# A change to a kernel

A Trainium2 kernel in raw Bass. Each change is traced through the code before it is run; then its result is given, and at the end why.

## The inputs

From the reference program:

~~~python
D_MODEL = 1024
BATCH = 1
SEQ = 256
DEPTH = 1
DEC_BATCH = 8
DEC_SEQ = 8
PAST_LEN = 2048
PAGE_SIZE = 128
D_MIX = D_MODEL
H_A = 4
DK_A = D_MIX // 2 // H_A
DV_A = D_MIX // 2 // H_A
H_B = 4
DV_B = D_MIX // 2 // H_B
DK_B = DV_B // 2
CONV_W = 4
CONV_CH = H_A * (2 * DK_A + DV_A)
CHUNK = 64
N_EXPERTS = 32
TOP_K = 4
D_FF = D_MODEL
SWIGLU_LIMIT = 7.0
SWIGLU_ALPHA = 1.702
MOE_BLOCK = 128
PLE_DIM = 256
EPS = 1e-6
NEG = -1e30
SPLITS = (CONV_CH, H_A * DV_A, H_A, H_A,
          H_B * DK_B, H_B * DK_B, H_B * DV_B, H_B * DV_B, H_B, H_B)
IN_W = sum(SPLITS)
kernel_name = "hymba_gdn_mlstm_moe_ple_step"
~~~

The reference program's inputs, by name, type and shape:

~~~text
x_prompt: float32 [1, 256, 1024]
x_sample: float32 [8, 8, 1024]
p_prompt: float32 [1, 1, 256, 256]
p_sample: float32 [1, 8, 8, 256]
state_conv: float32 [1, 8, 3, 1536]
state_gdn: float32 [1, 8, 4, 128, 128]
state_mlstm_c: float32 [1, 8, 4, 64, 128]
state_mlstm_n: float32 [1, 8, 4, 64]
state_mlstm_m: float32 [1, 8, 4]
norm_attn_g: float32 [1, 1024]
w_in: float32 [1, 1024, 3600]
conv_w: float32 [1, 4, 1536]
gdn_a_log: float32 [1, 4]
gdn_dt_bias: float32 [1, 4]
gdn_norm_g: float32 [1, 128]
mlstm_i_bias: float32 [1, 4]
mlstm_f_bias: float32 [1, 4]
mlstm_norm_g: float32 [1, 512]
w_out: float32 [1, 1024, 1024]
norm_moe_g: float32 [1, 1024]
router_w: float32 [1, 1024, 32]
router_b: float32 [1, 32]
expert_w_gu: float32 [1, 32, 1024, 2048]
expert_b_gu: float32 [1, 32, 2048]
expert_w_down: float32 [1, 32, 1024, 1024]
expert_b_down: float32 [1, 32, 1024]
norm_ple_g: float32 [1, 1024]
ple_gate_w: float32 [1, 1024, 1024]
ple_w: float32 [1, 256, 1024]
final_norm_g: float32 [1024]
~~~

## The kernel

This version passes the check below. Parts that the changes do not touch are left out, as marked.

~~~python
from contextlib import ExitStack
import concourse.bass as bass
from concourse import mybir
F32 = mybir.dt.float32
I32 = mybir.dt.int32
F32R = mybir.dt.float32r
ALU = mybir.AluOpType
ACT = mybir.ActivationFunctionType
AX = mybir.AxisListType.X
P = 128
D = 1024
KD = D // P
FF = 1024
H = 4
DK = 128
# ... lines 16 to 18 left out
NSEQ = 8
LS = 8
TP = 256
NTOK = TP + NSEQ * LS
# ... lines 23 to 40 left out
XCS = CW - 1 + LS
XC = XCW + NSEQ * XCS
# ... lines 43 to 48 left out
def build(nc, a, o):
    with ExitStack() as ctx:
        sems = {}
        def sb(name, shape, dt=F32):
            return ctx.enter_context(nc.sbuf_tensor(name, shape, dt))
        def sem(name):
            if name not in sems:
                sems[name] = ctx.enter_context(nc.semaphore(name))
            return sems[name]
# ... lines 58 to 60 left out
        xT = sb("xT", [P, KD, NTOK])
        Sf = sb("Sf", [P, NSEQ * H * DK])
        S = Sf[:, :].rearrange("p (s h v) -> p s h v", s=NSEQ, h=H)
        Cs = sb("Cs", [P, NSEQ, 2, DK + 1])
        SC = sb("SC", [P, 15, H * P])
        ident = sb("ident", [P, P])
        ones = sb("ones", [P, P])
        upto = sb("upto", [P, P])
        upto_s = sb("upto_s", [64, 64])
        before = sb("before", [P, P])
        seg_s = sb("seg_s", [64, 64])
        negU = sb("negU", [P, P])
        negU_s = sb("negU_s", [64, 64])
        negL = sb("negL", [P, P])
        negL_s = sb("negL_s", [64, 64])
        lastr = sb("lastr", [P, P])
        lastr_s = sb("lastr_s", [64, 64])
        inds = sb("inds", [64, NSEQ])
        inds4 = sb("inds4", [64, 4])
        lasts = sb("lasts", [64, NSEQ])
        iota_i = sb("iota_i", [P, SL], I32)
        iota_s = sb("iota_s", [P, SL])
        prow = sb("prow", [77, P])
        pcol = sb("pcol", [P, 77])
        bc16 = sb("bc16", [P, 16])
        rbias = sb("rbias", [P, NE])
        g16 = sb("g16", [P, 3, 16])
        z8 = sb("z8", [P, 3, 8])
        t8 = sb("t8", [P, 3, 8])
        gl8 = sb("gl8", [P, 3, 8])
        coef = sb("coef", [P, 8])
        beta = sb("beta", [P, 3, H])
        igc = sb("igc", [P, 3, H])
        gcb = sb("gcb", [P, 3, 8])
        gto = sb("gto", [P, 3, 8])
        ex = sb("ex", [P, 3, 12])
        kco = sb("kco", [P, 3, H])
        glx = sb("glx", [64, NSEQ, 8])
        egx = sb("egx", [P, NSEQ, 8])
        ms = sb("ms", [P, 3, 12, H])
        st = sb("st", [P, 3, 2, H])
        fx = sb("fx", [64, NSEQ, H])
        ftp = sb("ftp", [P, NSEQ, 2])
# ... lines 104 to 109 stand in the diff
        w16 = sb("w16", [P, KD, 32])
        stack = sb("stack", [P, 32])
        rw = sb("rw", [P, KD, NE])
        lg = sb("lg", [P, 3, NE])
        posb = sb("posb", [P, 3, NB])
        gateb = sb("gateb", [P, 3, NB])
        etabf = sb("etabf", [P, NB])
        etab = sb("etab", [P, NB], I32)
        ntotf = sb("ntotf", [P, 1])
        ntot = sb("ntot", [P, 1], I32)
        MPREV, MCUM, MT, MNEW, DEN, RDEN, EINT, EMT, WL, FT = range(10)
        PB = [ctx.enter_context(nc.psum_tensor(f"bank{i}", [P, 512], F32)) for i in range(8)]
        at = 0
        def take(n):
            nonlocal at
            at += n
            return ring[:, at - n:at]
        qkv = take(NCH * NTOK).rearrange("p (c t) -> p c t", c=NCH)
        assert at <= 2 * SLOTW
        at = 2 * SLOTW
        qm = take(H * NTOK).rearrange("p (h t) -> p h t", h=H)
        kp = take(2 * NTOK).rearrange("p (q t) -> p q t", q=2)
        Sp = take(H * DK).rearrange("p (h v) -> p h v", h=H)
        Cp = take(2 * (DK + 1)).rearrange("p (q v) -> p q v", q=2)
        va = [take(H * (DK + 1)).rearrange("p (h v) -> p h v", h=H) for t in range(2)]
        assert at <= 4 * SLOTW
        at = 4 * SLOTW
        xcf = take(NCH * XC)
        xc = xcf.rearrange("p (c t) -> p c t", c=NCH)
        szo = take(8 * NTOK).rearrange("p (c t) -> p c t", c=8)
        lvl = take(7 * P).rearrange("p (l x) -> p l x", l=7)
        va.append(take(H * (DK + 1)).rearrange("p (h v) -> p h v", h=H))
        assert at <= NGU * SLOTW
        wbuf = [ring[:, (8 + 2 * i) * SLOTW:(10 + 2 * i) * SLOTW].rearrange("p (k n) -> p k n", k=KD) for i in range(2)]
        wo = ring[:, 8 * SLOTW:12 * SLOTW].rearrange("p (k n) -> p k n", k=KD)
        wple = ring[:, 8 * SLOTW:12 * SLOTW].rearrange("p (k n) -> p k n", k=KD)
        fgain = ring[:, 4 * SLOTW:4 * SLOTW + D]
        srow = ring[:, 10 * SLOTW:11 * SLOTW]
        xs = XS[:, :, :].rearrange("p t d -> p (t d)")
        vexp = [xs[0:64, 512 * i:512 * i + 512].rearrange("p (s v) -> p s v", s=4) for i in range(H)]
        crow = xcf[0:27, 0:NCH * P]
        scf = SC[:, :, :].rearrange("p b x -> p (b x)")
# ... lines 152 to 168 left out
        def strip_rows(g):
            return strips[:, g:g + H, 24:280].rearrange("p h (s c) -> p h s c", c=32)[:, :, :, 0:LS]
        def strip(g, i):
            return strips[:, g, 24 + 32 * i - LS * (i % 4):56 + 32 * i - LS * (i % 4)]
# ... lines 173 to 197 left out
        gT = etake(NTOK)
# ... lines 199 to 207 left out
        lgp = scf[:, 2048:2048 + NTOK]
        ptk = scf[:, 3072:3072 + 3 * PLE].rearrange("p (t d) -> p t d", t=3)
        pT = scf[:, 3840:3840 + 2 * NTOK].rearrange("p (k t) -> p k t", k=2)
# ... lines 211 to 251 left out
        def _(sp):
# ... lines 253 to 260 left out
            for g, (_, c0) in enumerate(GROUPS):
# ... lines 262 to 270 left out
                if g == 1:
# ... lines 272 to 274 left out
                    for s in range(NSEQ):
                        sp.dma_start(ms[LS * s:LS * s + LS, 2, MPREV, :], a["state_mlstm_m"][0, s:s + 1, :].to_broadcast([LS, H]))\
                            .then_inc(sem("S_in"), 16)
                    sp.dma_start(Cs[:, :, :, 0:DK].rearrange("p s q v -> p (s q) v"),
                                 a["state_mlstm_c"].rearrange("o s (q h) k v -> (h k) (o s q) v", h=2)).then_inc(sem("C_in"), 16)
                    sp.dma_start(Cs[:, :, :, DK:DK + 1].rearrange("p s q v -> p (s q) v"),
                                 a["state_mlstm_n"].rearrange("o s (q h) (k u) -> (h k) (o s q) u", h=2, u=1),
                                 allow_slow_non_contiguous=True).then_inc(sem("C_in"), 16)
                    sp.dma_start(gmoe[:, :, :].rearrange("p h (j i) -> p h j i", i=2),
                                 a["norm_moe_g"].rearrange("o (h j p i) -> p (o h) j i", h=2, j=2, i=2)).then_inc(sem("rw_in"), 16)
                    sp.dma_start(rbias[:, :], a["router_b"].to_broadcast([P, NE])).then_inc(sem("rw_in"), 16)
                    sp.dma_start(rw[:, :, :], a["router_w"].rearrange("o (k p) n -> p (o k) n", p=P)).then_inc(sem("rw_in"), 16)
            sp.wait_ge(sem("proj"), sum(x < 6 for x, _ in PROD))
            sp.dma_start(wo[:, 4:8, :], w_out[:, 4:8, :]).then_inc(sem("wo_in"), 16)
            sp.wait_ge(sem("proj"), len(PROD))
            sp.dma_start(wo[:, 0:4, :], w_out[:, 0:4, :]).then_inc(sem("wo_in"), 16)
            sp.wait_ge(sem("wqS_ps"), 1)
            sp.wait_ge(sem("strips"), 2)
            load_pair(sp, 0, 0)
            sp.wait_ge(sem("Sp_done"), 2)
            sp.dma_start(o["gdn_p"][0, 0].rearrange("h k v -> k h v"), Sp).then_inc(sem("p_stored"), 16)
            sp.wait_ge(sem("Cp_done"), 2)
            sp.dma_start(o["c_p"].rearrange("o b (q h) k v -> (h k) (o b q) v", h=2), Cp[:, :, 0:DK]).then_inc(sem("p_stored"), 16)
            sp.dma_start(o["n_p"].rearrange("o b (q h) (k u) -> (h k) (o b q) u", h=2, u=1), Cp[:, :, DK:DK + 1],
                         allow_slow_non_contiguous=True).then_inc(sem("p_stored"), 16)
            sp.wait_ge(sem("mnew"), 2)
            sp.dma_start(o["m_p"][0], ms[0:1, 1, MNEW, :]).then_inc(sem("out"), 16)
            sp.wait_ge(sem("p_stored"), 48)
            sp.wait_ge(sem("kb_ps"), 3)
            load_pair(sp, 0, 2)
            sp.wait_ge(sem("wqS_ps"), 2)
            load_pair(sp, 0, 4)
            sp.wait_ge(sem("mix"), 6)
            for t in range(3):
                sp.dma_start(ptk[0:ROWS[t], t, :], tok_dram(p_in, t)).then_inc(sem("p_in"), 16)
            sp.dma_start(plw, a["ple_w"].rearrange("o (k p) n -> p (o k) n", p=P)).then_inc(sem("p_in"), 16)
            sp.wait_ge(sem("Ss_done"), H)
            sp.dma_start(o["gdn_s"].rearrange("o s h k v -> k (o s h) v"), S.rearrange("p s h v -> p (s h) v"))\
                .then_inc(sem("S_stored"), 16)
            sp.wait_ge(sem("vx"), H + 2)
            load_pair(sp, 0, 6)
            sp.wait_ge(sem("x1_ps"), 5)
            for c in range(NGU, NCK, 2):
# ... lines 318 to 335 stand in the diff
            with sp.Fori(0, rest) as i:
                b = i + 1
                e = sp.value_load(etab[0:1, bass.ds(b + 1, 1)], min_val=0, max_val=NE - 1)
                for c in range(0, NGU, 2):
                    sp.wait_ge(sem("w_used"), used(b, c + 1))
                    load_pair(sp, e, c)
                e = sp.value_load(etab[0:1, bass.ds(b, 1)], min_val=0, max_val=NE - 1)
                for c in range(NGU, NCK, 2):
                    sp.wait_ge(sem("w_used"), used(b, c + 1))
                    load_pair(sp, e, c)
            e = sp.value_load(etab[0:1, bass.ds(last_b, 1)], min_val=0, max_val=NE - 1)
            for i in range(0, NDN, 2):
                sp.wait_ge(sem("w_used"), used(last_b, i + 1))
                sp.dma_start(ring[:, i * SLOTW:(i + 2) * SLOTW], w_dn[e, :, i // 2, :]).then_inc(sem(f"w_full{i}"), 16)
            w_ple = a["ple_gate_w"].rearrange("o (k p) n -> p (o k) n", p=P)
            for i in range(NDN):
                sp.wait_ge(sem("w_used"), used(last_b, NGU + i))
                sp.dma_start(wple[:, 2 * i:2 * i + 2, :], w_ple[:, 2 * i:2 * i + 2, :]).then_inc(sem("ple_in"), 16)
            sp.dma_start(fgain, a["final_norm_g"].rearrange("(o d) -> o d", o=1).to_broadcast([P, D])).then_inc(sem("fgain_in"), 16)
            sp.wait_ge(sem("y_ready"), 1)
            sp.dma_start(y_out[1], X[0:64, 2, :]).then_inc(sem("out"), 16)
            sp.wait_ge(sem("y_ready"), 2)
            sp.dma_start(y_out[0][0:P, :], X[:, 0, :]).then_inc(sem("out"), 16)
            for m in range(2):
                sp.wait_ge(sem("y_ready"), 3 + m)
# ... lines 361 to 367 stand in the diff
            def link(ins):
                n[0] += 1
                ins.then_inc(sem("pool_chain"), 1)
                pool.wait_ge(sem("pool_chain"), n[0])
            def keep(ap, pattern, base, cm, fill, op=ALU.is_ge):
                link(nc.gpsimd.affine_select(out=ap, in_=ap, compare_op=op, fill=fill, base=base, pattern=pattern,
                                             channel_multiplier=cm))
            def fill(ap, v):
                link(nc.gpsimd.memset(ap, v))
            fill(ident[:], 0.0)
            keep(ident[:], [[-1, P]], 0, 1, 1.0, ALU.not_equal)
            nc.gpsimd.memset(ones[:], 1.0).then_inc(sem("consts"), 1)
            fill(epsc[:, 0:1], EPS)
            fill(epsc[:, 1:2], float(DK) * EPS)
            fill(mhalf[:], -0.5)
            fill(xc[:, :, 0:CW - 1], 0.0)
            for t in range(3):
                fill(va[t][:, :, DK:DK + 1], 1.0)
            fill(qm, 0.0)
            fill(g16[:], 0.0)
            fill(w16[:, :, 16:32], 0.0)
            fill(gcb[:], 0.0)
            fill(gto[:], 0.0)
            fill(nst[:], 1.0)
            fill(lg[:], 0.0)
            fill(XS[64:128, 2, :], 0.0)
            nc.gpsimd.memset(ms[:], 0.0).then_inc(sem("consts"), 1)
            def rsqrt(ready, count, done, out, in_):
                pool.wait_ge(sem(ready), count)
                sh = list(in_.shape)
                e = mhalf[0:sh[0], :] if len(sh) == 2 else None
                nc.gpsimd.tensor_tensor(out, in_, e.to_broadcast(sh), ALU.pow).then_inc(sem(done), 1)
            for t in range(3):
                rsqrt("ms0", t + 1, "rs0", nst[0:ROWS[t], 2, t:t + 1], nst[0:ROWS[t], 1, t:t + 1])
            def segments(ap, cols=False):
                v = ap if cols else ap.rearrange("p (s i) -> p s i", s=NSEQ)
                z = [] if cols else [[0, LS]]
                keep(v, [[-LS, NSEQ]] + z, 0, 1, 0.0)
                keep(v, [[LS, NSEQ]] + z, LS - 1, -1, 0.0)
            fill(upto[:], 1.0)
            keep(upto[:], [[1, P]], 0, -1, 0.0)
            fill(seg_s[:], 1.0)
# ... lines 410 to 426 left out
            keep(lasts[:], [[-LS, NSEQ]], -(LS - 1), 1, 1.0, ALU.not_equal)
            fill(lastr_s[:], 0.0)
            keep(lastr_s[:].rearrange("p (s i) -> p s i", s=NSEQ), [[-LS, NSEQ], [0, LS]], -(LS - 1), 1, 1.0, ALU.not_equal)
# ... lines 430 to 440 left out
            for i, c in enumerate(order):
# ... lines 442 to 444 left out
                nc.gpsimd.tensor_tensor(SC[:, 4 + i % 2, 0:NTOK], qkv[:, c, :], qkv[:, c, :], ALU.mult).then_inc(sem("sq"), 1)
# ... lines 446 to 451 left out
            for t in range(3):
                for i in range(2):
                    R = ROWS[t]
                    rsqrt("hms", 2 * t + i + 1, "hrs", ms[0:R, t, 10 + i, :], st[0:R, t, i, :])
# ... lines 456 to 458 left out
            for t in range(3):
                R = ROWS[t]
                rsqrt("ms", 1 + t, "rs", nst[0:R, 2, t:t + 1], nst[0:R, 1, t:t + 1])
            for i in range(6):
                t = [2, 0, 1, 2, 0, 1][i]
                rsqrt("ms", 4 + i, "rs", nst[0:ROWS[t], 2, t:t + 1], nst[0:ROWS[t], 1, t:t + 1])
        @block.tensor
        def _(pe):
            mm = nc.tensor.matmul
            turn = nc.tensor.transpose
# ... lines 469 to 472 left out
            for c in range(NCH):
                turn(PB[1][:, 24 * c:24 * c + 24], srow[0:24, c * P:c * P + P], ident[0:24, 0:24])
            for c in range(16):
                last = turn(PB[2][:, NE * c:NE * c + NE], srow[32:64, spread(c, 4)], ident[32:64, 32:64])
            last.then_inc(sem("rows_used"), 1)
            pe.wait_ge(sem("params_in"), 16 * 6)
            turn(PB[0][:, 0:77], prow[:, :], ident[0:77, 0:77]).then_inc(sem("pcolT"), 1)
            def turn_x():
                for t in range(3):
                    R = ROWS[t]
                    pe.wait_ge(sem("xs"), t + 1)
                    for hb in range(2):
# ... lines 485 to 487 left out
                        for k in range(4):
                            c = 4 * hb + k
                            last = turn(PB[4 + i % 2][:, k * P:k * P + R], XS[0:R, t, c * P:c * P + P], ident[0:R, 0:R])
                        last.then_inc(sem("xsT"), 1)
            def turn_rows_x(t, banks):
                R = ROWS[t]
                for hb in range(2):
                    for k in range(4):
                        c = 4 * hb + k
                        last = turn(PB[banks[hb]][:, k * P:k * P + R], X[0:R, t, c * P:c * P + P], ident[0:R, 0:R])
# ... lines 498 to 503 left out
            for i in range(2):
                for g in range(4):
                    last = mm(PB[0][32 * g:32 * g + 32, 0:NTOK], w16[:, 4 * i + g, :], xT[:, 4 * i + g, :], start=(i == 0), stop=(i == 1),
                              skip_group_check=True)
            last.then_inc(sem("g16_ps"), 1)
            def project(j, k):
# ... lines 510 to 520 left out
                else:
                    ins = mm(out[:, 0:NTOK], w[:, k, c * P:c * P + P], xT[:, k, :], start=(k == 0), stop=(k == KD - 1))
# ... lines 523 to 530 left out
            def norm_pair(p):
                if p == 0:
                    pe.wait_ge(sem("rows_out"), 2)
                for i in (2 * p, 2 * p + 1):
# ... lines 535 to 537 left out
                    mm(PB[1 + i % 2][:, 0:NTOK], ones[:], SC[:, 4 + i % 2, 0:NTOK], start=True, stop=True).then_inc(sem("nrm"), 1)
# ... lines 539 to 564 left out
            for c in range(NCH):
                turn(bank(3 + c // 4, 27, c % 4, P), SC[:, 14, 27 * c:27 * c + 27], ident[:]).then_inc(sem("cnewT"), 1)
            fill(KD)
            def prepare(t):
# ... lines 569 to 578 left out
                for h in range(H):
                    last = turn(bank(3, R, h, P), qkv[:, 4 + h, tk], ident[:])
                last.then_inc(sem("kqv_ps"), 1)
                for h in range(H):
                    last = turn(bank(4, R, h, P), qkv[:, 8 + h, tk], ident[:])
                last.then_inc(sem("kqv_ps"), 1)
            def turn_decay(t):
                R = ROWS[t]
                pe.wait_ge(sem("P1"), t + 1)
                for h in range(H):
                    last = turn(bank(5, R, h, R), B_P1[t][0:R, h, 0:R], ident[0:R, 0:R])
                last.then_inc(sem("A_ps"), 1)
            def invert_y(t, l, b):
                R = ROWS[t]
                for h in range(H):
                    last = mm(bank(b, R, h, R), B_A[t][0:R, h, 0:R], ident[0:R, 0:R] if l == 0 else B_W[t][0:R, h, 0:R],
                              start=True, stop=True)
                last.then_inc(sem("Y_ps"), 1)
            def invert_tw(t, l, b):
                R = ROWS[t]
                Tl = [ident[0:R, 0:R] if l == 0 else B_T[t][0:R, h, 0:R] for h in range(H)]
# ... lines 600 to 605 left out
            def sample_step(n):
# ... lines 607 to 616 left out
                elif n == 2:
                    for h in range(H):
                        turn(out(0, h), B_P1[2][0:64, h, :], ident[0:64, 0:64])
                    for h in range(H):
                        last = mm(out(1, h), qkv[:, 4 + h, tk], qkv[:, h, tk], start=True, stop=True)
                elif n in (3, 4):
                    for h in range(H):
                        last = turn(bank(7, 64, h, P), qkv[:, (4 if n == 3 else 8) + h, tk], ident[:])
                else:
                    l, second = divmod(n - 5, 2)
                    for h in range(H):
                        Tl = ident[0:64, 0:64] if l == 0 else B_T[2][0:64, h, :]
                        if not second:
                            last = mm(out(0, h), B_A[2][0:64, h, :], ident[0:64, 0:64] if l == 0 else B_W[2][0:64, h, :],
# ... lines 631 to 643 left out
            pe.wait_ge(sem("A"), 1)
# ... lines 645 to 647 left out
            pe.wait_ge(sem("A"), 2)
# ... lines 649 to 704 left out
            def gdn_state_sample():
                pe.wait_ge(sem("wT"), 2)
                pe.wait_ge(sem("S_in"), 16 + 16 * NSEQ)
# ... lines 708 to 737 left out
            def gdn_turn(t):
                R = ROWS[t]
                pe.wait_ge(sem("on"), t + 1)
                for h in range(H):
                    last = turn(bank(1 if t < 2 else 3, P, h, R), B_ON[t][0:R, h, :], ident[0:R, 0:R])
                last.then_inc(sem("mixT_ps"), 1)
            def m_scores(t):
# ... lines 745 to 750 left out
                for q in range(2):
                    last = turn(bank(6, R, q, P), kp[:, q, tk], ident[:])
                last.then_inc(sem("kb_ps"), 1)
            def m_old_state_sample():
# ... lines 755 to 757 left out
                for q in range(2):
                    for j in range(4):
                        for hh in range(2):
                            for g in range(2):
                                i = 4 * g + j
                                last = mm(PB[1][64 * hh + 32 * g:64 * hh + 32 * g + 32, 129 * q:129 * q + 129],
                                          strip(2 * H + 2 * q + hh, i), Cs[:, i, q, :], start=(j == 0), stop=(j == 3),
                                          skip_group_check=True)
                last.then_inc(sem("qC_ps"), 1)
            def m_last_max(t):
                pe.wait_ge(sem("mt"), t + 1)
                mm(PB[7][0:ROWS[t], 0:H], lastr[:] if t < 2 else lastr_s[:], ms[0:ROWS[t], t, MT, :], start=True, stop=True)\
                    .then_inc(sem("mnew_ps"), 1)
            def m_turn_scores(t):
                R = ROWS[t]
                pe.wait_ge(sem("s"), t + 1)
                for h in range(H):
                    last = turn(bank(5, R, h, R), M_S[0:R, h, 0:R], ident[0:R, 0:R])
                last.then_inc(sem("sT_ps"), 1)
            def m_num(t):
                R = ROWS[t]
                pe.wait_ge(sem("sT"), t + 1)
                pe.wait_ge(sem("mnew"), t + 1)
# ... lines 781 to 798 left out
            def m_forget_sample():
                pe.wait_ge(sem("fx"), 1)
                mm(PB[6][:, 0:NSEQ * H], ones[0:64, :], fx[:].rearrange("p s h -> p (s h)"), start=True, stop=True)\
                    .then_inc(sem("ft_ps"), 1)
            def m_update_sample(q):
# ... lines 804 to 809 left out
                if q == 0:
                    for i in range(4):
                        last = mm(PB[3][:, NTOK + NSEQ * (i // 2):NTOK + NSEQ * (i // 2) + NSEQ], M_KW[0:64, i, :], inds[:, :],
                                  start=(i % 2 == 0), stop=(i % 2 == 1), skip_group_check=True)
                last.then_inc(sem("dC_ps"), 1)
            def m_turn(t):
                R = ROWS[t]
                pe.wait_ge(sem("hn"), t + 1)
                for h in range(H):
                    last = turn(bank(7, P, h, R), M_ON[t][0:R, h, :], ident[0:R, 0:R])
# ... lines 820 to 878 left out
            for t in range(3):
                R = ROWS[t]
                for k in range(2):
                    last = turn(PB[3 + 3 * k][:, OFF[t]:OFF[t] + R], ptk[0:R, t, P * k:P * k + P], ident[0:R, 0:R])
            last.then_inc(sem("turned"), 1)
            gdn_state_update(2)
            pe.wait_ge(sem("x1"), 4)
            pe.wait_ge(sem("taken"), TAKEN["pT"])
# ... lines 887 to 903 left out
            router_part(6, 256, NTOK)
# ... lines 905 to 921 left out
            pe.wait_ge(sem("Cs_done"), 2)
# ... lines 923 to 931 left out
                .then_inc(sem("turned"), 1)
# ... lines 933 to 941 left out
            def turn_rows(b):
                pe.wait_ge(sem("xrow"), b + 1)
                for j in range(4):
                    last = turn(PB[7][:, P * j:P * j + P], xrow[:, spread(j, 2)], ident[:, :])
                last.then_inc(sem("xg_ps"), 1)
            def turn_select(b, bank):
                pe.wait_ge(sem("selg"), b + 1)
                for t in range(3):
                    last = turn(PB[bank][:, P * t:P * t + P], SELG[:, t, :, :].rearrange("p h s -> p (h s)"), ident[:, :])
# ... lines 951 to 957 left out
                    for d in range(2 if t == 2 else 1):
                        for h in range(2):
                            r = (h + d) % 2
                            out = PB[Y_BANKS[t][h]]
                            if t < 2:
                                last = mm(out[:, :], SELT[SL * h:SL * h + SL, P * t:P * t + P], yS[SL * h:SL * h + SL, :],
                                          start=True, stop=True)
                            else:
                                last = mm(out[64 * r:64 * r + 64, 0:256], SELT[SL * h:SL * h + SL, 256:320],
                                          yS[SL * h:SL * h + SL, 256 * r:256 * r + 256], start=True, stop=True, skip_group_check=True)
                    last.then_inc(sem("x2_ps"), 1)
            def up_chunk(b, c):
                if c % 2 == 0:
                    pe.wait_ge(sem(f"w_full{c}"), 16 * b + 16)
                w = slot(c)
                for j in range(2):
                    for h in range(2):
                        last = mm(PB[j][SL * h:SL * h + SL, :], xg[:, c % 4, c // 4, :], w[:, FF * h + 512 * j:FF * h + 512 * j + 512],
                                  start=(c == 0), stop=(c == NGU - 1), skip_group_check=True)
                last.then_inc(sem("w_used"), 1)
            def down_chunk(b, c, at):
                if c % 2 == 0:
                    pe.wait_ge(sem(f"w_full{at}"), 16 * b + (16 if at == c else 32))
                w = slot(at)
                for kk in range(2):
                    for h in range(2):
                        last = mm(PB[4][SL * h:SL * h + SL, :], act_t[:, 2 * (c - NGU) + kk, :], w[:, D * kk + 512 * h:D * kk + 512 * h + 512],
                                  start=(c == NGU and kk == 0), stop=(c == NCK - 1 and kk == 1), skip_group_check=True)
                last.then_inc(sem("w_used"), 1)
            def turn_hidden(b):
                pe.wait_ge(sem("hS"), b + 1)
                if not (type(b) is int and b == 0):
                    pe.wait_ge(sem("up"), b)
                for m in range(KD):
                    last = turn(PB[2 + m // 4][:, P * (m % 4):P * (m % 4) + P], hS[:, spread(m, 4)], ident[:, :])
                last.then_inc(sem("hT_ps"), 1)
            def down(b):
                pe.wait_ge(sem("act"), b + 1)
                for c in range(NGU, NCK):
                    down_chunk(b, c, c)
            def expert(b, age):
                pe.wait_ge(sem("xg"), b + 1)
# ... lines 1000 to 1005 stand in the diff
                    if age >= 2 and c == 3:
                        scatter(b - 2)
                    if c == 5:
                        gather(b + 1, age)
                if age >= 2:
                    pe.wait_ge(sem("x2"), 6 * (b - 2) + 7)
                if age >= 1:
                    down(b - 1)
                turn_rows(b + 1)
                if age >= 1:
                    turn_select(b - 1, 5)
                turn_hidden(b)
            pe.wait_ge(sem("XN"), 3)
            pe.wait_ge(sem("pw"), 1)
            ple_part_sample()
            gather(0)
            turn_rows(0)
            pe.wait_ge(sem("pw"), 6)
            pe.wait_ge(sem("Cs_done"), 3)
            expert(0, 0)
            expert(1, 1)
            rest = pe.value_load(ntot[0:1, 0:1], min_val=NE - 2, max_val=NB - 3)
            with pe.Fori(0, rest) as i:
                expert(i + 2, 2)
            last_b = rest + 1
            SUMB = [(5, 6), (7, 3), (0, 1)]
            def sum_slots(t, start, stop):
                for h in range(2):
                    last = mm(PB[SUMB[t][h]][0:ROWS[t], :], SELT[SL * h:SL * h + SL, OFF[t]:OFF[t] + ROWS[t]],
                              yS[SL * h:SL * h + SL, :], start=start, stop=stop, skip_group_check=True)
                return last
            def sum_bias(t):
                for n in range(2):
                    mm(PB[SUMB[t][n]][0:ROWS[t], :], gT[0:NE, OFF[t]:OFF[t] + ROWS[t]], bdr[:, 512 * n:512 * n + 512],
                       start=False, stop=False, skip_group_check=True)
            pe.wait_ge(sem("selT"), rest + 1)
            pe.wait_ge(sem("yS"), rest + 1)
            pe.wait_ge(sem("x2"), 6 * rest + 1)
            pe.wait_ge(sem("taken"), TAKEN["gT"])
            pe.wait_ge(sem("bdr_in"), 16)
            for t in (0, 2):
                sum_slots(t, True, False)
                sum_bias(t)
            pe.wait_ge(sem("xg"), last_b + 2)
            pe.wait_ge(sem("up"), last_b + 1)
# ... lines 1051 to 1088 left out
        def _(act):
# ... lines 1090 to 1111 left out
            A(pcol[:, :], PB[0][:, 0:77], ACT.Copy).then_inc(sem("pcol"), 1)
            act.wait_ge(sem("rows_used"), 1)
            for w in range(CW - 1):
                last = A(xc[:, :, XCW + w::XCS], PB[1][:, 0:24 * NCH].rearrange("p (c s w) -> p c s w", c=NCH, w=CW - 1)[:, :, :, w],
                         ACT.Copy)
            last.then_inc(sem("rows_out"), 1)
            A(bgu[:].rearrange("p c e -> p (c e)"), PB[2][:, :], ACT.Copy).then_inc(sem("rows_out"), 1)
# ... lines 1119 to 1127 left out
            def proj_out(j):
# ... lines 1129 to 1132 left out
                if name in ("k", "q", "v"):
                    ch = {"q": 0, "k": 4, "v": 8}[name] + c
                    A(xc[:, ch, CW - 1:XCW], src[:, 0:TP], ACT.Copy)
                    last = A(xc[:, ch, XCW:XC].rearrange("p (s x) -> p s x", s=NSEQ)[:, :, CW - 1:XCS],
                             src[:, TP:NTOK].rearrange("p (s x) -> p s x", s=NSEQ), ACT.Copy)
                elif name == "qkb" and c < 2:
                    A(qm[0:64, 2 * c, :], src[0:64, 0:NTOK], ACT.Copy, scale=DQ ** -0.5)
                    last = A(qm[64:128, 2 * c + 1, :], src[64:128, 0:NTOK], ACT.Copy, scale=DQ ** -0.5)
                elif name == "qkb":
                    last = A(kp[:, c - 2, :], src[:, 0:NTOK], ACT.Copy)
                elif name == "vb":
                    R = ROWS[c]
                    last = A(va[c][0:R, :, 0:DK], src[0:R, :].rearrange("p (h v) -> p h v", h=H), ACT.Copy)
                elif name == "z":
                    act.wait_ge(sem("proj"), j + 1)
                    last = A(szo[:, c, :], src[:, 0:NTOK], ACT.Silu)
                else:
                    last = A(szo[:, 4 + c, :], src[:, 0:NTOK], ACT.Sigmoid)
# ... lines 1151 to 1156 left out
            def silu(i):
# ... lines 1158 to 1161 left out
                A(qkv[:, ch, TP:NTOK].rearrange("p (s x) -> p s x", s=NSEQ),
                  src[:, XCW:XC].rearrange("p (s x) -> p s x", s=NSEQ)[:, :, 0:LS], ACT.Silu).then_inc(sem("silu"), 1)
            def roots(p):
                for i in (2 * p, 2 * p + 1):
# ... lines 1166 to 1169 left out
                    A(SC[:, 2 + i % 2, 0:NTOK], PB[1 + i % 2][:, 0:NTOK], ACT.Sqrt, bias=epsc[:, 1:2] if q else epsc[:, 0:1],
                      scale=float(DK) if q else 1.0).then_inc(sem("nrm_out"), 1)
# ... lines 1172 to 1175 left out
            for j in range(LATE):
                if j == 18:
                    act.wait_ge(sem("rows_stored"), 32)
                if 18 <= j <= 21:
                    ins = A(strips[:, 3 * (j - 18):3 * (j - 17), :].rearrange("p g c -> p (g c)"), ones[:, 0:1].to_broadcast([P, 3 * 280]),
                            ACT.Copy, scale=0.0)
                    if j == 21:
                        ins.then_inc(sem("strips"), 1)
                if j == 22:
                    act.wait_ge(sem("strips"), 1)
                    A(strip_rows(0), qkv[:, 0:H, 256:320].rearrange("p h (s i) -> p h s i", i=LS), ACT.Copy)
                    A(strip_rows(2 * H), qm[:, :, 256:320].rearrange("p h (s i) -> p h s i", i=LS), ACT.Copy).then_inc(sem("strips"), 1)
# ... lines 1188 to 1203 left out
                if j == 13:
                    act.wait_ge(sem("silu"), NCH)
                    act.wait_ge(sem("conv"), NCH)
                    for c in range(3):
                        act.wait_ge(sem("cnewT"), 4 * c + 4)
                        A(crow[0:27, 512 * c:512 * c + 512], PB[3 + c][0:27, :], ACT.Copy).then_inc(sem("crow"), 4)
            def ps(b, R, w):
                return PB[b][0:R, :].rearrange("p (h x) -> p h x", h=H)[:, :, 0:w]
            def take_weights(t):
                act.wait_ge(sem("wT_ps"), t)
                if t == 1:
                    A(B_WT[1][:, :, :], ps(2, P, P), ACT.Copy, scale=-1.0).then_inc(sem("wT"), 1)
                else:
                    A(strip_rows(H), ps(2, P, 64).rearrange("p h (s i) -> p h s i", i=LS), ACT.Copy, scale=-1.0).then_inc(sem("wT"), 1)
            def take_values(t):
# ... lines 1219 to 1224 left out
                A(B_VN[t][0:R, :, :], src, ACT.Copy).then_inc(sem("vnew"), 1)
            def take_scores(t):
                R = ROWS[t]
                act.wait_ge(sem("sT_ps"), t + 1)
                A(M_ST[0:R, :, 0:R], ps(5, R, R), ACT.Copy).then_inc(sem("sT"), 1)
            def decay_scores(t):
                R = ROWS[t]
                act.wait_ge(sem("marg"), t + 1)
                A(ms[0:R, t, EINT:EMT + 1, :], ms[0:R, t, EINT:EMT + 1, :], ACT.Exp).then_inc(sem("mexp"), 1)
                A(M_P[0:R, :, 0:R], M_P[0:R, :, 0:R], ACT.Exp).then_inc(sem("pexp"), 1)
            def decay_weights(t):
                R = ROWS[t]
                act.wait_ge(sem("warg"), t + 1)
                A(ms[0:R, t, WL:FT + 1, :], ms[0:R, t, WL:FT + 1, :], ACT.Exp).then_inc(sem("wexp"), 1)
# ... lines 1239 to 1241 left out
            A(Sp, ps(3, P, P), ACT.Copy).then_inc(sem("Sp_done"), 1)
# ... lines 1243 to 1248 left out
            A(Cp, PB[4][:, 0:258].rearrange("p (q v) -> p q v", q=2), ACT.Copy).then_inc(sem("Cp_done"), 1)
# ... lines 1250 to 1259 left out
            for h in range(H):
                for s in range(NSEQ):
                    last = A(S[:, s, h, :], S[:, s, h, :], ACT.Copy, scale=egx[:, s, h:h + 1])
# ... lines 1263 to 1265 left out
            for q in range(2):
                for s in range(NSEQ):
                    last = A(Cs[:, s, q, :], Cs[:, s, q, :], ACT.Copy, scale=ftp[:, s, q:q + 1])
# ... lines 1269 to 1271 left out
            for t in range(3):
                act.wait_ge(sem("x1"), 2 * t + 2)
                if t > 0:
                    act.wait_ge(sem("ss"), 3 + t)
                squares(t, junk).then_inc(sem("ss"), 1)
                if t == 0:
                    act.wait_ge(sem("turned"), TURNED["pT_ps"])
                    for k in range(2):
                        last = A(pT[:, k, :], PB[3 + 3 * k][:, 0:NTOK], ACT.Copy)
                    last.then_inc(sem("taken"), 1)
            act.wait_ge(sem("dS_ps"), 2 + H)
            for t in range(3):
                A(XS[0:ROWS[t], t, :], X[0:ROWS[t], t, :], ACT.Copy).then_inc(sem("XN"), 1)
            def ple_out(t):
                R = ROWS[t]
                for n in range(2):
                    act.wait_ge(sem("pw_ps"), 2 * t + n + 1)
                    r0 = 64 * n if t == 2 else 0
                    A(pw[t][0:R, 512 * n:512 * n + 512], PB[PW_BANKS[t][n]][r0:r0 + R, :], ACT.Copy).then_inc(sem("pw"), 1)
            act.wait_ge(sem("S_stored"), 16)
            ple_out(0)
            act.wait_ge(sem("routed"), ROUTED["larg"])
            A(t3[1][:, :, :], t3[1][:, :, :], ACT.Exp).then_inc(sem("taken"), 1)
            ple_out(1)
            def take_rows(b):
                act.wait_ge(sem("xrow_ps"), b + 1)
                A(xrow, PB[7][:, :], ACT.Copy).then_inc(sem("xrow"), 1)
            def take_hidden(b):
                act.wait_ge(sem("w_used"), used(b, NGU - 1))
                A(hS[:, 0:512], PB[0][:, :], ACT.Copy)
                A(hS[:, 512:1024], PB[1][:, :], ACT.Copy).then_inc(sem("hS"), 1)
            def take_select(b, bank):
                act.wait_ge(sem("selT_ps"), b + 1)
                A(SELT, PB[bank][:, 0:3 * P], ACT.Copy).then_inc(sem("selT"), 1)
            def take_y(b):
                act.wait_ge(sem("w_used"), used(b + 1, NCK - 1))
                A(yS, PB[4][:, :], ACT.Copy).then_inc(sem("yS"), 1)
            def gate(b):
                act.wait_ge(sem("gt"), b + 1)
                A(sg, gt, ACT.Sigmoid, scale=ALPHA).then_inc(sem("sig"), 1)
            def expert(b, age):
                if age >= 1:
                    gate(b - 1)
# ... lines 1315 to 1320 stand in the diff
                    take_y(b - 1)
                    take_select(b - 1, 5)
            take_rows(0)
            ple_out(2)
            expert(0, 0)
            expert(1, 1)
            rest = act.value_load(ntot[0:1, 0:1], min_val=NE - 2, max_val=NB - 3)
            with act.Fori(0, rest) as i:
                expert(i + 2, 2)
            last_b = rest + 1
            gate(last_b)
            take_select(last_b, 2)
            act.wait_ge(sem("w_used"), NCK * last_b + NCK)
            A(yS, PB[4][:, :], ACT.Copy).then_inc(sem("yS"), 1)
            SUMB = [(5, 6), (7, 3), (0, 0)]
            for i in range(3):
                t = LAST_ORDER[i]
                act.wait_ge(sem("x1"), 6 + 2 * i + 2)
                squares(t, XS[:, t, :]).then_inc(sem("ss"), 1)
            for i in range(6):
                t, m = LAST_ORDER[i // 2], i % 2
                R = ROWS[t]
                act.wait_ge(sem("gate_ps"), i + 1)
                act.wait_ge(sem("rs"), 3 + i // 2 + 1)
                if i >= 2:
                    act.wait_ge(sem("x3"), i - 1)
                r0 = 64 if i == 1 else 0
                A(gsc[i % 2][0:R, :], PB[SUMB[t][m]][r0:r0 + R, :], ACT.Sigmoid, scale=nst[0:R, 2, t:t + 1]).then_inc(sem("gate"), 1)
                if i < 4 and m == 1:
                    act.wait_ge(sem("x3"), i + 1)
                    squares(t, XS[:, t, :]).then_inc(sem("ss"), 1)
                if i >= 4:
                    act.wait_ge(sem("x3"), i + 1)
                    A(XS[:, 1, 512 * m:512 * m + 512], X[:, 1, 512 * m:512 * m + 512], ACT.Square, scale=1.0 / 32.0,
                      accum_out=nst[:, 0, m:m + 1]).then_inc(sem("ss"), 1)
        @block.vector
        def _(dve):
            V = nc.vector
            n = [0]
            def link(ins):
                n[0] += 1
                ins.then_inc(sem("dve_chain"), 1)
# ... lines 1363 to 1372 left out
            def mean_square(i, t):
                R = ROWS[t]
                dve.wait_ge(sem("ss"), i)
                tell(V.tensor_scalar(nst[0:R, 1, t:t + 1], nst[0:R, 0, t:t + 1], 1.0 / D, EPS, ALU.mult, ALU.add), "ms")
# ... lines 1377 to 1388 left out
            tell(V.tensor_reduce(stack[:, :], ident[:, :].rearrange("p (g e) -> p e g", g=4), AX, ALU.add), "stack")
# ... lines 1390 to 1394 left out
            tell(V.tensor_copy(SC[:, 6, 0:NTOK], PB[0][:, 0:NTOK]), "g16_part")
# ... lines 1396 to 1411 left out
            tell(V.tensor_tensor(glx[:, :, :], bc(gl8[0:64, 2, :], 1, NSEQ), bc(inds[:, :], 2, 8), ALU.mult), "gl8")
            dve.wait_ge(sem("rows_out"), 1)
            L = XC - (CW - 1)
            def unit_length(p):
                for i in (2 * p, 2 * p + 1):
                    ch = 4 + i if i < 4 else i - 4
                    dve.wait_ge(sem("nrm_out"), i + 1)
                    r = SC[:, 2 + i % 2, 0:NTOK]
# ... lines 1420 to 1450 left out
            tell(V.tensor_copy(new[:, :, 3:27].rearrange("p c (s w) -> p c s w", w=3),
                               xc[:, :, XCW:XC].rearrange("p c (s x) -> p c s x", s=NSEQ)[:, :, :, LS:XCS]), "cnew")
# ... lines 1453 to 1457 left out
            def prepare(t):
# ... lines 1459 to 1462 left out
                tell(V.tensor_tensor(B_DG[t][0:R, :, 0:R], bc(ident[0:R, 0:R], 1, H), bc(gcb[0:R, t, 0:4], 2, R), ALU.mult), "diag")
# ... lines 1464 to 1480 left out
                tell(V.tensor_tensor(B_A[t][0:R, :, 0:R], ps(5, R), bc(beta[0:R, t, :], 2, R), ALU.mult), "A")
# ... lines 1482 to 1486 left out
            def invert_tw(t, l, n, b):
# ... lines 1488 to 1490 left out
                old = [bc(ident[0:R, 0:R], 1, H)] * 2 if l == 0 else [B_T[t][0:R, :, 0:R], B_W[t][0:R, :, 0:R]]
# ... lines 1492 to 1494 left out
            def sample_step(step):
# ... lines 1496 to 1512 left out
                else:
# ... lines 1514 to 1516 left out
                    else:
                        old = [bc(ident[0:64, 0:64], 1, H)] * 2 if l == 0 else [B_T[2][0:64, :, :], B_W[2][0:64, :, :]]
# ... lines 1519 to 1524 left out
            tell(V.tensor_tensor(B_DG[2][0:64, :, :], bc(ident[0:64, 0:64], 1, H), bc(gcb[0:64, 2, 0:4], 2, 64), ALU.mult), "diag")
# ... lines 1526 to 1536 left out
            def mv(t, i):
                return ms[0:ROWS[t], t, i, :]
            def moments(t, i, src):
# ... lines 1540 to 1542 left out
                tell(V.tensor_scalar(st[0:R, t, i, :], st[0:R, t, i, :], 1.0 / DK, EPS, ALU.mult, ALU.add), "hms")
            def normed(t, i, src, out, name):
                R = ROWS[t]
                dve.wait_ge(sem("hrs"), 2 * t + i + 1)
                tell(V.tensor_tensor(out[0:R, :, :], src[0:R, :, :], bc(ms[0:R, t, 10 + i, :], 2, DK), ALU.mult), name)
# ... lines 1548 to 1567 left out
            def gdn_state(t):
                dve.wait_ge(sem("Sp_done"), 1)
                link(V.tensor_tensor(Sp, Sp, bc(ex[:, 1, 8:12], 2, DK), ALU.mult))
                dve.wait_ge(sem("dS_ps"), 2)
                tell(V.tensor_tensor(Sp, Sp, ps(3, P, P), ALU.add), "Sp_done")
            def gdn_spread(h):
                tell(V.tensor_tensor(vexp[h][:, :, :], bc(B_VN[2][0:64, h, :], 1, 4), bc(inds4[:, :], 2, DK), ALU.mult), "vx")
# ... lines 1575 to 1579 left out
            def m_diag(t):
                R = ROWS[t]
                tell(V.tensor_tensor(M_DG[0:R, :, 0:R], bc(ident[0:R, 0:R], 1, H), bc(igc[0:R, t, :], 2, R), ALU.mult), "diag")
                if t == 1:
                    V.tensor_copy(mv(1, MPREV), mv(0, MNEW))
                if t == 2:
                    dve.wait_ge(sem("S_in"), 16 + 16 * NSEQ)
# ... lines 1587 to 1604 left out
            def m_weights(t):
                R = ROWS[t]
                dve.wait_ge(sem("mnew_ps"), t + 1)
                tell(V.tensor_copy(mv(t, MNEW), PB[7][0:R, 0:H]), "mnew")
                dve.wait_ge(sem("mnew"), t + 1)
                V.tensor_tensor(mv(t, WL), igc[0:R, t, :], mv(t, MNEW), ALU.subtract)
                link(V.tensor_tensor(mv(t, FT), mv(t, MPREV), mv(t, MNEW), ALU.subtract))
                tell(V.tensor_tensor(ms[0:R, t, WL:FT + 1, :], ms[0:R, t, WL:FT + 1, :], bc(gto[0:R, t, 4:8], 1, 2), ALU.add), "warg")
            def m_keys(t):
# ... lines 1614 to 1618 left out
                for hh in range(2):
                    ins = V.tensor_tensor(M_KW[0:R, hh::2, 64 * hh:64 * hh + 64],
                                          PB[6][0:R, 0:256].rearrange("p (q x) -> p q x", q=2)[:, :, 64 * hh:64 * hh + 64],
                                          bc(ms[0:R, t, WL, hh::2], 2, DQ), ALU.mult)
                tell(ins, "kw")
            def m_out(t):
# ... lines 1625 to 1629 left out
                if t == 2:
                    for hh in range(2):
                        ins = V.tensor_tensor(M_NUM[0:64, hh::2, :],
                                              PB[1][64 * hh:64 * hh + 64, 0:258].rearrange("p (q v) -> p q v", q=2),
                                              bc(ms[0:64, 2, EINT, hh::2], 2, DK + 1), ALU.mult)
                    link(ins)
                for q in range(2):
# ... lines 1637 to 1640 left out
                    else:
                        if t == 1:
                            link(V.tensor_tensor(dst, PB[5 + q][0:R, 0:258].rearrange("p (h v) -> p h v", h=2),
                                                 bc(ms[0:R, t, EINT, 2 * q:2 * q + 2], 2, DK + 1), ALU.mult))
# ... lines 1645 to 1647 left out
                link(V.scalar_tensor_tensor(mv(t, DEN), M_NUM[0:R, :, DK], -1.0, M_NUM[0:R, :, DK], ALU.mult, ALU.max))
                link(V.tensor_tensor(mv(t, DEN), mv(t, DEN), mv(t, EMT), ALU.max))
                link(V.reciprocal(mv(t, RDEN), mv(t, DEN)))
                link(V.tensor_tensor(M_N[0:R, :, :], M_NUM[0:R, :, 0:DK], bc(mv(t, RDEN), 2, DK), ALU.mult))
                moments(t, 1, M_N[0:R, :, :])
            def m_state(t):
                src = PB[4][:, 0:258].rearrange("p (q v) -> p q v", q=2)
                V.tensor_copy(ftp[0:64, 0, :], ms[0:64, 1, FT, 0::2])
                link(V.tensor_copy(ftp[64:128, 0, :], ms[64:128, 1, FT, 1::2]))
                dve.wait_ge(sem("Cp_done"), 1)
                link(V.tensor_tensor(Cp, Cp, bc(ftp[:, 0, :], 2, DK + 1), ALU.mult))
                dve.wait_ge(sem("dC_ps"), 2)
                tell(V.tensor_tensor(Cp, Cp, src, ALU.add), "Cp_done")
            def m_spread(q):
                for hh in range(2):
                    ins = V.tensor_tensor(vexp_m[2 * q + hh][:, :, :], bc(va[2][0:64, 2 * q + hh, 0:DK], 1, 4), bc(inds4[:, :], 2, DK), ALU.mult)
                tell(ins, "vx")
            def m_add(q):
                dve.wait_ge(sem("decayed"), H + q + 1)
                dve.wait_ge(sem("dC_ps"), 3 + q)
                for n in range(2):
                    ins = V.tensor_tensor(Cs[:, 4 * n:4 * n + 4, q, 0:DK], Cs[:, 4 * n:4 * n + 4, q, 0:DK],
                                          PB[CS_BANKS[q][n]][:, :].rearrange("p (s v) -> p s v", s=4), ALU.add)
                tell(ins, "Cs_done")
            def m_add_sums():
                dve.wait_ge(sem("decayed"), H + 2)
                tell(V.tensor_tensor(nrow[:, :, :], Cs[:, :, :, DK],
                                     PB[3][:, NTOK:NTOK + 2 * NSEQ].rearrange("p (q s) -> p s q", q=2), ALU.add), "Cs_done")
# ... lines 1676 to 1709 left out
            tell(V.tensor_tensor(fx[:, :, :], bc(ms[0:64, 2, FT, :], 1, NSEQ), bc(lasts[:, :], 2, H), ALU.mult), "fx")
# ... lines 1711 to 1718 left out
            for hh in range(2):
                ins = V.tensor_copy(ftp[64 * hh:64 * hh + 64, :, :],
                                    PB[6][64 * hh:64 * hh + 64, 0:NSEQ * H].rearrange("p (s h) -> p s h", h=H)[:, :, hh::2])
# ... lines 1722 to 1747 left out
            for i, (b, c0, c1) in enumerate(((3, 0, 256), (6, 256, NTOK))):
# ... lines 1749 to 1777 left out
            dve.wait_ge(sem("taken"), TAKEN["lexp"])
# ... lines 1779 to 1783 left out
            dve.wait_ge(sem("turned"), TURNED["pos_ps"])
# ... lines 1785 to 1860 left out
            for k in range(2, -(-NTOK // SL)):
# ... lines 1862 to 1931 left out
            tell(V.tensor_scalar(nst[:, 1, 1:2], nst[:, 0, 0:1], nst[:, 0, 1:2], EPS, ALU.add, ALU.add), "ms")
# ... lines 1933 to 1940 left out
_OUTS = [("y_p", (1, TP, D)), ("y_s", (NSEQ, LS, D)), ("conv_p", (1, 1, CW - 1, NCH * P)), ("gdn_p", (1, 1, H, DK, DK)),
         ("c_p", (1, 1, H, DQ, DK)), ("n_p", (1, 1, H, DQ)), ("m_p", (1, 1, H)),
         ("conv_s", (1, NSEQ, CW - 1, NCH * P)), ("gdn_s", (1, NSEQ, H, DK, DK)), ("c_s", (1, NSEQ, H, DQ, DK)),
         ("n_s", (1, NSEQ, H, DQ)), ("m_s", (1, NSEQ, H))]
# ... lines 1945 to 1960 left out
~~~

## The check

Each version is built for the chip and then run in the instruction-level simulator with its race detector on. The run must end, and the outputs must be finite and agree with the reference within bounds. A version can fail by a data race, a semaphore race, a deadlock, NaN or inf, wrong values, a read of memory that it has not written, or a refusal by the build. The simulator fills memory that was never written with NaN and refuses most reads of bytes that still belong to an earlier tile. The race detector takes semaphore waits and drains, with what follows from them, as order. Queue order serves between TensorE's matmuls and transposes, except in the row-tile case below; on another engine it does not order a compute instruction's write after an earlier compute instruction's read, whatever the distance. It also counts as data races, when nothing orders them, two engines on one PSUM bank and 32-partition quadrant, reads included; two matmuls from different row tiles of one tiling mode into one bank and quadrant; and two Pool instructions in which different Q7 cores both read or both write the same 16 partitions, the cores being counted from each operand's start partition. A wait on an engine's compute instruction covers its earlier compute instructions. Most reads of SBUF or PSUM bytes last written under another tensor's name are refused, padding included.

## Change 1, to the kernel above

~~~diff
--- before.py
+++ after.py
@@ -104,6 +104,7 @@
         nst = sb("nst", [P, 4, 3])
         gmoe = sb("gmoe", [P, 2, 4])
         nrow = sb("nrow", [P, NSEQ, 2])
+        nT = sb("nT", [2 * NSEQ, P])
         mhalf = sb("mhalf", [P, 1])
         epsc = sb("epsc", [P, 2])
         bgu = sb("bgu", [P, 16, NE])
@@ -318,18 +319,16 @@
                 load_pair(sp, 0, c)
             sp.wait_ge(sem("lg_part"), 2)
             sp.dma_start(bdr, a["expert_b_down"].rearrange("o e n -> (o e) n")).then_inc(sem("bdr_in"), 16)
+            sp.wait_ge(sem("mnew"), 3)
+            sp.dma_start(o["m_s"][0], ms[0:LS * NSEQ:LS, 2, MNEW, :]).then_inc(sem("out"), 16)
+            sp.wait_ge(sem("Cs_done"), 3)
+            sp.dma_start(o["c_s"].rearrange("o s (q h) k v -> (h k) (o s q) v", h=2),
+                         Cs[:, :, :, 0:DK].rearrange("p s q v -> p (s q) v")).then_inc(sem("C_stored"), 16)
             for c in range(0, NGU, 2):
                 sp.wait_ge(sem("w_used"), used(0, c + 1))
                 load_pair(sp, 1, c)
-            sp.wait_ge(sem("mnew"), 3)
-            for s in range(NSEQ):
-                sp.dma_start(o["m_s"][0, s:s + 1, :], ms[LS * s:LS * s + 1, 2, MNEW, :]).then_inc(sem("out"), 16)
-            sp.wait_ge(sem("Cs_done"), 3)
-            sp.dma_start(o["c_s"].rearrange("o s (q h) k v -> (h k) (o s q) v", h=2),
-                         Cs[:, :, :, 0:DK].rearrange("p s q v -> p (s q) v")).then_inc(sem("C_stored"), 16)
-            sp.dma_start(o["n_s"].rearrange("o s (q h) (k u) -> (h k) (o s q) u", h=2, u=1),
-                         nrow[:, :, :].rearrange("p s (q u) -> p (s q) u", u=1), allow_slow_non_contiguous=True)\
-                .then_inc(sem("out"), 16)
+            sp.wait_ge(sem("n_turned"), 1)
+            sp.dma_start(o["n_s"].rearrange("o s (q h) k -> (o s q) (h k)", h=2), nT[:, :]).then_inc(sem("out"), 16)
             sp.wait_ge(sem("routed"), ROUTED["tables"])
             rest = sp.value_load(ntot[0:1, 0:1], min_val=NE - 2, max_val=NB - 3)
             last_b = rest + 1
@@ -361,7 +360,7 @@
                 sp.dma_start(y_out[0][P:2 * P, 512 * m:512 * m + 512], X[:, 1, 512 * m:512 * m + 512]).then_inc(sem("out"), 16)
             sp.wait_ge(sem("C_stored"), 16)
             sp.wait_ge(sem("S_stored"), 16)
-            sp.wait_ge(sem("out"), 16 * (2 + NSEQ + 4))
+            sp.wait_ge(sem("out"), 16 * (3 + 4))
         @block.gpsimd
         def _(pool):
             n = [0]
@@ -1000,6 +999,7 @@
                 for c in range(NGU):
                     up_chunk(b, c)
                     if age == 0 and c == 2:
+                        turn(PB[2][0:2 * NSEQ, NTOK:NTOK + P], nrow[:, :, :].rearrange("p s q -> p (s q)"), ident[:])
                         for t in range(3):
                             last = turn(PB[2][0:NE, OFF[t]:OFF[t] + ROWS[t]], gateb[0:ROWS[t], t, 0:NE], ident[0:ROWS[t], 0:ROWS[t]])
                         last.then_inc(sem("turned"), 1)
@@ -1315,6 +1315,7 @@
                 if age == 0:
                     act.wait_ge(sem("turned"), TURNED["gT_ps"])
                     A(gT[0:NE, :], PB[2][0:NE, 0:NTOK], ACT.Copy).then_inc(sem("taken"), 1)
+                    A(nT[:, :], PB[2][0:2 * NSEQ, NTOK:NTOK + P], ACT.Copy).then_inc(sem("n_turned"), 1)
                 take_rows(b + 1)
                 take_hidden(b)
                 if age >= 1:
~~~

### Trace

1. The diff, hunk by hunk.
- Hunk 1: new SBUF tensor `nT`, [16, 128] fp32.
- Hunk 2 (SP): the `m_s` store becomes one DMA from `ms[0:64:8, 2, MNEW, :]`; it and the `c_s` store move ahead of the `load_pair(sp, 1, c)` loop with their waits `mnew` 3 and `Cs_done` 3. The `n_s` store now reads `nT` behind new semaphore `n_turned`.
- Hunk 3 (SP): the final wait on `out` goes from `16 * (2 + NSEQ + 4)` to `16 * (3 + 4)`.
- Hunk 4 (PE): a transpose of `nrow` into `PB[2][0:16, 320:448]` in `expert(0, 0)` at c == 2.
- Hunk 5 (ACT): a copy of that PSUM region into `nT`, incrementing `n_turned`.

2. The count on `out`. Before: `m_p` 1, `m_s` 8, `n_s` 1, the y stores 1 + 1 + 2 = 4. Total 14, and the constant is 16 * 14 = 224, which agrees. After: `m_p` 1, `m_s` 1, `n_s` 1, y 4. Total 7, constant 16 * 7 = 112. The one printed wait on `out` asks for the full total, so only all seven completions meet it.

3. The moved SP waits: can the earlier position hang? SP now waits `mnew` >= 3 and `Cs_done` >= 3 before loading block 1's up weights. PE already has `pe.wait_ge(sem("Cs_done"), 3)` before `expert(0, 0)`, and the `w_used` counts `used(0, c + 1)` that the loop waits on come from `up_chunk` inside `expert(0, 0)`. So `Cs_done` 3 cannot depend on block 1's weights. `mnew` 3 comes from `m_weights(2)` on VectorE; the call order is left out, but PE's `m_num(2)` waits on `mnew` 3 and is part of the mixer stage that feeds `x1`. Both stores keep their own waits. No wait was dropped; the old `n_s` store's dependence on `Cs_done` 3 moves to PE (step 5).

4. The wait on `n_turned`. ACT increments it once, in `expert(0, 0)` under `age == 0`, after `turned` reaches `TURNED["gT_ps"]`. PE gives that increment at c == 2 of block 0, needing `w_full0`, `w_full2` from `load_pair(sp, 0, 0)` and `(sp, 0, 2)`, both issued earlier on SP. Nothing on that path needs what SP issues after the new wait (`routed` wait, the `Fori` loads). One increment, one wait at 1: no ambiguity and no cycle.

5. The new transpose: who writes `nrow` first? `m_add_sums` writes all of `nrow[:, :, :]` and tells `Cs_done`. The tellers of `Cs_done` are `m_add(0)`, `m_add(1)` and `m_add_sums`, three in all, on one engine. `pe.wait_ge(sem("Cs_done"), 3)` stands directly before `expert(0, 0)`, so the write is ordered before the read in whatever order the three are called. Operands: input [128, 16] contiguous in SBUF, identity [128, 128], output 16 partitions by 128 fp32 columns in PSUM. Columns 320 to 447 are bytes 1280 to 1791, inside the 2 KiB bank. The form matches `turn(..., SC[:, 14, 27 * c:27 * c + 27], ident[:])`: all 128 rows in, narrow out. The output is [n, 128] for an input [128, n], as the shapes require.

6. Neighbours on PE in bank 2, quadrant 0. The three `gateb` transposes follow, writing partitions 0:32, columns 0:128, 128:256 and 256:320, disjoint from 320:448. Could the row-tile rule fire? The new transpose starts at partition 0 with 128 rows, as do t = 0 and t = 1; t = 2 has 64 rows from partition 0. All start at row tile 0, so queue order serves. Does a later transpose destroy the result? The Trainium skill, "PSUM — Partial Sum Buffer", states that a first-in-group matmul clears the written bits over the bank and quadrant but not the data, and that four transposes packed in one bank are fine because nothing accumulates. The bytes at 320:448 stay readable.
Earlier readers of bank 2: `Y_BANKS`, `PW_BANKS` and `CS_BANKS` are left out. The new transpose sits immediately before the gate transposes with no wait between, so it inherits every wait they have, and the check's bank-and-quadrant rule already forces any other engine's earlier access to bank 2, partitions 0 to 31, to be ordered before that point. Partitions 0:16 lie within that quadrant.

7. ACT's read. `act.wait_ge(sem("turned"), TURNED["gT_ps"])` is met by `last.then_inc(sem("turned"), 1)` on the t = 2 gate transpose; the check says a wait on an engine's compute instruction covers its earlier compute instructions, and the new transpose is earlier. The number of `turned` increments is unchanged. The region read is exactly the one written.

8. The next PE write to bank 2 after that read: is it ordered? `turn_hidden(0)` writes `PB[2 + m // 4][:, ...]`, all 512 columns for m = 0 to 3, after `pe.wait_ge(sem("hS"), 1)`. `hS` is incremented by the second copy in `take_hidden(0)`, which ACT runs after the `nT` copy in `expert(0, 0)`; the wait covers ACT's earlier instructions. Between c == 2 and there, `up_chunk` writes banks 0 and 1, `turn_rows(1)` bank 7. `gather(1, 0)` at c == 5 is left out; ACT's `take_rows` reads its rows from `PB[7]`. The `taken` increment stays on the `gT` copy, so `taken` no longer marks ACT's last read of bank 2. The printed PE wait on `TAKEN["gT"]` stands after the `Fori` loop, far later. A VectorE access to bank 2 gated on that count is not printed; its reading of the hidden banks comes after `hT_ps`, hence after `hS`.

9. Values of `n_s`. `nrow[p, s, q]` has p = (h k) with h of 2, k of 64. The transpose gives row 2s + q, column 64h + k. The destination `"o s (q h) k -> (o s q) (h k)"` on shape (1, 8, 4, 64): row (s, q) starts at s * 256 + q * 128, column h * 64 + k. For s = 0, q = 0 offsets 0 to 127; s = 3, q = 1 offsets 896 to 1023; s = 7, q = 1 offsets 1920 to 2047. Head index 2q + h as before. `nT` is written whole by ACT before the DMA reads it.

10. The strided `m_s` source. `ms[0:64:8, 2, MNEW, :]` names partitions 0, 8, ..., 56, the same rows as `LS * s` for s = 0 to 7, shape [8, 4] against `o["m_s"][0]` [8, 4]. The step is on dim 0. The Trainium skill, "DMA: Bandwidth & Descriptors", says the descriptor generator takes the partition from dim 0 and warns only about later dims stepping partitions; the one-row step rule is given for compute engines. Whether the builder accepts a step of 8 there the Trainium skill does not say, and no other printed DMA uses one. A bounds check on a flat span could include the rows between those named; those lie inside `ms`, written by the memset and `m_weights(2)`, ordered by `mnew` 3.

11. Space: `nT` adds 512 bytes per partition; the total cannot be formed from the printed lines.

12. Weighing. Counts, layouts and waits close. The riskiest new access is ACT's read of `PB[2][0:16, 320:448]` against PE's next write there, closed by `pe.wait_ge(sem("hS"), b + 1)`. Left open are the partition-strided DMA source and the 512 bytes, either of which would show as a build refusal. Neither follows from a printed line, so the version is expected to pass.

Verdict before the run: it passes the check (chance of passing: 77 in 100).

### Result

The version passed the check. It also gave the right result on a Trainium2 chip.

## Why change 1 passed

A near version failed with a data race:

~~~text
PsumBankConflict: PSUM bank conflict (core 0): Activation READ(bank2) and the earlier PE WRITE(bank2) both use PSUM bank 2, partitions 0-31, and nothing orders them: the earlier instruction is PE instruction #952 and engine Activation is only synchronized with PE instructions through #951.
Prior Instruction I-1666 :  PE Matmult out=[dt.float32@bank2_set+320:[[512, 16], [1, 128]]] in=[dt.float32@ident_set:[[128, 128], [1, 128]], dt.float32@nrow_set:[[16, 128], [1, 16]]] start_tensor_calc=True stop_tensor_calc=True is_transpose=True tile_size=(128, 32) tile_position=(0, 0)  update:S[n_ps]++1
[cut]
~~~

From that version to this one:

~~~diff
--- before.py
+++ after.py
@@ -1000,8 +1000,8 @@
                     up_chunk(b, c)
                     if age == 0 and c == 2:
+                        turn(PB[2][0:2 * NSEQ, NTOK:NTOK + P], nrow[:, :, :].rearrange("p s q -> p (s q)"), ident[:])
                         for t in range(3):
                             last = turn(PB[2][0:NE, OFF[t]:OFF[t] + ROWS[t]], gateb[0:ROWS[t], t, 0:NE], ident[0:ROWS[t], 0:ROWS[t]])
                         last.then_inc(sem("turned"), 1)
-                        turn(PB[2][0:2 * NSEQ, NTOK:NTOK + P], nrow[:, :, :].rearrange("p s q -> p (s q)"), ident[:]).then_inc(sem("n_ps"), 1)
                     if age >= 2 and c == 3:
                         scatter(b - 2)
@@ -1316,5 +1316,4 @@
                     act.wait_ge(sem("turned"), TURNED["gT_ps"])
                     A(gT[0:NE, :], PB[2][0:NE, 0:NTOK], ACT.Copy).then_inc(sem("taken"), 1)
-                    act.wait_ge(sem("n_ps"), 1)
                     A(nT[:, :], PB[2][0:2 * NSEQ, NTOK:NTOK + P], ACT.Copy).then_inc(sem("n_turned"), 1)
                 take_rows(b + 1)
~~~

The weakest place is PSUM bank 2, partitions 0-31, where TensorE now writes two results and ScalarE reads both. The rule comes from the check and from the Trainium skill, "PSUM — Partial Sum Buffer": two engines on one bank and 32-partition quadrant collide even when their columns are disjoint.

The position of the new `turn(PB[2][0:2 * NSEQ, NTOK:NTOK + P], nrow...)` keeps it right. It stands before the three `gateb` transposes, so `last.then_inc(sem("turned"), 1)` sits on the last TensorE write of the group. By the check's rule, `act.wait_ge(sem("turned"), TURNED["gT_ps"])` then covers all four transposes before either copy starts.

The near version put the `nrow` transpose after that increment, with its own `n_ps`. The message names it as the prior instruction: `bank2_set+320`, 16 partitions by 128 columns, input `nrow_set`, `update:S[n_ps]++1`. It is PE instruction #952, while Activation is synchronized only through #951, the transpose carrying `turned`. The printed text names the read only as bank2, but it is the `gT` copy of `PB[2][0:NE, 0:NTOK]`: that copy stands between the `turned` wait and `act.wait_ge(sem("n_ps"), 1)`, and the `nT` copy comes after a wait on #952 itself. Columns 0:320 and 320:448 do not overlap, yet the bank and quadrant are shared. The `n_ps` wait guarded the `nT` copy, not the `gT` copy.

The trace in hindsight. Step 7 decided it: the `turned` wait covers the earlier `nrow` transpose, though the step applied this to the `nT` copy and did not name the `gT` copy, the read that raced in the near version.

Step 6's "All start at row tile 0, so queue order serves" stands: the passing run reported no race between row tiles. 

Step 3 rested on the left-out call order for `mnew`, step 5 on the left-out call list for `Cs_done`, step 6 on left-out bank tables, step 8 on the left-out `gather`. The pass, with the right result on the chip, settles the strided `ms[0:64:8, ...]` DMA source and the 512 added bytes.

To carry over. When a matmul or transpose is added into a PSUM bank and quadrant that another engine already reads, check that the existing reader's wait is met by an increment on the new write or on a later compute instruction of TensorE, or that TensorE waits for that read before the new write, or that other waits or drains order the two; disjoint columns and a separate semaphore for the new reader do not protect the old one.
